# A change to a kernel

A Trainium2 kernel in raw Bass. Each change is traced through the code before it is run; then its result is given, and at the end why.

## The inputs

From the reference program:

~~~python
D_MODEL = 1024
BATCH = 1
SEQ = 512
DEPTH = 1
N_META = 16
BLOCK = 128
N_PAD = BLOCK - N_META
EPS = 1e-6
N_BRANCH = 4
SB_DIM = 64
SB_HEADS = D_MODEL // 128
SB_W = SB_HEADS * SB_DIM
RET_QK = 64
RET_V = 128
RET_HEADS = D_MODEL // 256
RET_QK_W = RET_HEADS * RET_QK
RET_V_W = RET_HEADS * RET_V
RW_DIM = 64
RW_HEADS = D_MODEL // 128
RW_W = RW_HEADS * RW_DIM
RW_W_LORA = 64
RW_A_LORA = 64
RW_V_LORA = 32
RW_G_LORA = 128
RW_IN = 3 * RW_W + RW_W_LORA + RW_A_LORA + RW_G_LORA
RW_LN_EPS = 64e-5
SW_DIM = 64
SW_QH = D_MODEL // 128
SW_KVH = SW_QH // 4
SW_G = SW_QH // SW_KVH
SW_Q_W = SW_QH * SW_DIM
SW_KV_W = SW_KVH * SW_DIM
WINDOW = 128
D_FF = 4 * D_MODEL
IN_SIZES = (SB_W, SB_W, SB_W,
            RET_QK_W, RET_QK_W, RET_V_W, RET_V_W,
            RW_IN,
            SW_Q_W, SW_KV_W, SW_KV_W,
            N_BRANCH * D_MODEL)
N_IN = 3 * SB_W + 2 * RET_QK_W + 2 * RET_V_W + RW_IN + SW_Q_W + 2 * SW_KV_W + N_BRANCH * D_MODEL
def setup_inputs(seed: int = 0) -> dict:
    key = jax.random.key(seed)
    keys = list(jax.random.split(key, 40))
    f32 = jnp.float32
    D = D_MODEL
    def nrm(shape, scale):
        return jax.random.normal(keys.pop(), shape, f32) * scale
    def gain(shape):
        return 1.0 + nrm(shape, 0.05)
    return {
        'x': nrm((BATCH, SEQ, D), 1.0),
        'meta': nrm((N_META, D), 1.0),
        'norm1_g': gain((DEPTH, D)),
        'w_in': nrm((DEPTH, D, N_IN), D ** -0.5),
        'rw_mu': jax.random.uniform(keys.pop(), (DEPTH, RW_IN), f32),
        'rw_w0': jax.random.uniform(keys.pop(), (DEPTH, RW_W), f32, -6.0, -1.0),
        'rw_w2': nrm((DEPTH, RW_W_LORA, RW_W), 0.5 * RW_W_LORA ** -0.5),
        'rw_a0': nrm((DEPTH, RW_W), 0.5),
        'rw_a2': nrm((DEPTH, RW_A_LORA, RW_W), 0.5 * RW_A_LORA ** -0.5),
        'rw_g2': nrm((DEPTH, RW_G_LORA, RW_W), RW_G_LORA ** -0.5),
        'rw_kk': 1.0 + nrm((DEPTH, RW_W), 0.1),
        'rw_ka': 1.0 + nrm((DEPTH, RW_W), 0.1),
        'rw_rk': nrm((DEPTH, RW_HEADS, RW_DIM), 0.1),
        'rw_ln_g': gain((DEPTH, RW_W)),
        'rw_ln_b': nrm((DEPTH, RW_W), 0.02),
        'rw_v0': nrm((DEPTH - 1, RW_W), 0.5),
        'rw_v1': nrm((DEPTH - 1, D, RW_V_LORA), D ** -0.5),
        'rw_v2': nrm((DEPTH - 1, RW_V_LORA, RW_W), 0.5 * RW_V_LORA ** -0.5),
        'sw_qn_g': gain((DEPTH, SW_DIM)),
        'sw_kn_g': gain((DEPTH, SW_DIM)),
        'sw_sink': nrm((DEPTH, SW_QH), 0.5),
        'p_sb': nrm((DEPTH, SB_W, D), SB_W ** -0.5),
        'p_ret': nrm((DEPTH, RET_V_W, D), RET_V_W ** -0.5),
        'p_rw': nrm((DEPTH, RW_W, D), RW_W ** -0.5),
        'p_sw': nrm((DEPTH, SW_Q_W, D), SW_Q_W ** -0.5),
        'w_o': nrm((DEPTH, D, D), D ** -0.5),
        'norm2_g': gain((DEPTH, D)),
        'w_up': nrm((DEPTH, D, D_FF), D ** -0.5),
        'w_down': nrm((DEPTH, D_FF, D), 0.5 * D_FF ** -0.5),
    }
def setup_inputs(seed=0):
    import zlib
    import numpy as np
    out = dict(_drawn_inputs(seed))
    spreads = {}
    factors = {'rw_w2': 8.0,
     'rw_kk': 2.827,
     'rw_ln_g': 4.39,
     'rw_ln_b': 8.0,
     'sw_qn_g': 8.0,
     'sw_kn_g': 8.0,
     'sw_sink': 8.0,
     'norm2_g': 2.855}
    for name, (base, spread) in spreads.items():
        noise = np.random.default_rng([zlib.crc32(name.encode()), seed]).standard_normal(out[name].shape)
        drawn = base * np.exp(spread * noise) if base else spread * noise
        out[name] = __import__('jax').numpy.asarray(drawn.astype(out[name].dtype))
    for name, factor in factors.items():
        out[name] = (out[name] * factor).astype(out[name].dtype)
    return out
~~~

## The kernel

This version passes the check below. Parts that the changes do not touch are left out, as marked.

~~~python
from contextlib import ExitStack
import numpy as np
import concourse.bass as bass
from concourse import mybir
ALU = mybir.AluOpType
ACT = mybir.ActivationFunctionType
AX = mybir.AxisListType
F32 = mybir.dt.float32
F32R = mybir.dt.float32r
P = 128
D = 1024
KD = D // P
# ... lines 13 to 15 left out
MB = 32
# ... lines 17 to 21 left out
HD = 64
SBH = 8
RWH = 8
RETH = 4
SWH = 8
CH = 64
NCHUNK = 1 + T // CH
# ... lines 29 to 70 left out
JOB_NO = {j: n for n, j in enumerate(JOBS)}
# ... lines 72 to 92 left out
for _n, _j in enumerate(JOBS):
# ... lines 94 to 103 left out
PIECES = [(n, i, k) for n, j in enumerate(JOBS) for k in [2 if j[0] in ("aq", "ak", "bq", "bk", "bg", "dq", "dk", "gate", "rgate") else 1]
          for i in range(k)]
FIRST_PIECE = {n: i for i, (n, part, _) in enumerate(PIECES) if part == 0}
SPILL_NO = {n: i for i, n in enumerate(n for n, j in enumerate(JOBS) if j[0] in SPILLED)}
assert all(UNIT_NO[units_of(j)[0]] % 2 == 0 for j in JOBS if j[0] in ("av", "bv", "wo"))
def pack_weights(w_in, p_sb, p_ret, p_rw, p_sw, w_o, w_up, w_down):
    ps = (p_sb, p_ret, p_rw, p_sw)
    out = np.empty((NU, P, UW), np.float32)
    for n, u in enumerate(UNITS):
# ... lines 113 to 120 left out
def constants():
# ... lines 122 to 124 left out
    cs, ct = i[:, None] % CH, np.arange(CH)[None, :]
# ... lines 126 to 130 left out
    start[[0] + [MB + CH * k for k in range(T // CH)]] = 0
# ... lines 132 to 166 left out
def build(nc, x, meta, weights, lora, consts, params, out):
    with ExitStack() as ctx:
# ... lines 169 to 190 left out
        at = [region]
# ... lines 192 to 196 left out
        at = [region]
# ... lines 198 to 214 left out
        at = [mix_at]
        KT = place("rw_k_tok", [P, T], at=at)
        BT = place("rw_b_tok", [P, T], at=at)
        VT = place("rw_v_tok", [P, T], at=at)
        FK = place("rw_wz", [P, RWH, 2, HD], at=at)
        AM = place("rw_scores", [P, RWH, 4, CH], at=at)
        XX = place("rw_x", [P, RWH, CH], at=at)
        TT = place("rw_t", [P, RWH, CH], at=at)
        C1 = place("rw_c1", [P, RWH, CH], at=at)
        MM = place("rw_m", [P, 2, RWH, CH], at=at)
# ... lines 225 to 227 left out
        at = [max(at[0], prep_end)]
        stage = place("stage", [P, 2, L], at=at)
        at = [mix_at]
        post = {k: place("rwp_" + k, [P, T], at=at) for k in ("sq", "rs", "bon")}
        top = SBUF_END - 4 * (2 * T + KD * T + KD * T + 2 * 4 * T)
        at = [top]
# ... lines 234 to 241 left out
        at = [sb_at]
# ... lines 243 to 252 left out
        at = [top - 4 * (2 * T + 2 * L + T) - 32]
# ... lines 254 to 260 left out
        at = [region]
# ... lines 262 to 272 left out
        at = [region]
# ... lines 274 to 280 left out
        at = [max(at[0], ret_end)]
# ... lines 282 to 291 left out
        at = [region]
# ... lines 293 to 299 left out
        pst = ctx.enter_context(nc.psum_tensor("pst", [P, 8, 512], F32))
# ... lines 301 to 307 left out
        def sem(name):
            return ctx.enter_context(nc.semaphore(name))
# ... lines 310 to 314 left out
        lo_ready = sem("lo_ready")
        dense_done = sem("dense_done")
        dve_step, act_step, pool_step = sem("dve_step"), sem("act_step"), sem("pool_step")
        rs_ready = sem("rs_ready")
        hn_ready = sem("hn_ready")
        ht_done = sem("ht_done")
        hhi_ready = sem("hhi_ready")
        hlo_ready = sem("hlo_ready")
        par_ready = sem("par_ready")
        zeros_ready, cbuf_zeroed = sem("zeros_ready"), sem("cbuf_zeroed")
        c_copied, c_mixed = sem("c_copied"), sem("c_mixed")
        wa_tanh, sg_tanh, sg_ready = sem("wa_tanh"), sem("sg_tanh"), sem("sg_ready")
        lora_done, lora_act = sem("lora_done"), sem("lora_act")
        kkr_ready, kksq_ready, kksum_done, kkclamped, rn_ready = (
            sem("kkr_ready"), sem("kksq_ready"), sem("kksum_done"), sem("kkclamped"), sem("rn_ready"))
        lg_ready, e_ready, rw_elem = sem("lg_ready"), sem("e_ready"), sem("rw_elem")
        tok_done, tok_act, tok_dve = sem("tok_done"), sem("tok_act"), sem("tok_dve")
        am_done, am_ready = sem("am_done"), sem("am_ready")
        m_ready = [sem("m_ready0"), sem("m_ready1")]
        c1_done = [sem("c1_done0"), sem("c1_done1")]
        c1_copied = [sem("c1_copied0"), sem("c1_copied1")]
# ... lines 336 to 342 stand in the diff
        post_done, postc_ready, postq_ready, postv_done, postr_ready = (
            sem("post_done"), sem("postc_ready"), sem("postq_ready"), sem("postv_done"), sem("postr_ready"))
        yf_ready, yh_ready, yl_ready = sem("yf_ready"), sem("yh_ready"), sem("yl_ready")
        merged_ready = sem("merged_ready")
        spill_copied = sem("spill_copied")
        spill_out = [sem("spill_out0"), sem("spill_out1")]
        gates_in, ret_qk_in, sw_in = sem("gates_in"), sem("ret_qk_in"), sem("sw_in")
        ret_g_in, ret_v_in = sem("ret_g_in"), sem("ret_v_in")
        out_done = sem("out_done")
        job_out = {k: sem(k + "_out") for k in
                   ("aq", "ak", "av", "gate", "proj", "wo", "up", "down")}
        gate_tanh = sem("gate_tanh")
        sb_diag_zeroed, sb_kmd_ready, sb_vmd_ready = sem("sb_diag_zeroed"), sem("sb_kmd_ready"), sem("sb_vmd_ready")
        zm_done, zm_ln, zm_sp, zm_arg, zm_a = (
            sem("zm_done"), sem("zm_ln"), sem("zm_sp"), sem("zm_arg"), sem("zm_a"))
        z_done, z_ln, z_sp, z_spm, z_cs, z_arg, z_a, z_am, o_done = (
            sem("z_done"), sem("z_ln"), sem("z_sp"), sem("z_spm"), sem("z_cs"), sem("z_arg"),
            sem("z_a"), sem("z_am"), sem("o_done"))
        sb_used = sem("sb_used")
        rg_tanh, rqd_ready, rsz_zeroed = sem("rg_tanh"), sem("rqd_ready"), sem("rsz_zeroed")
        rkt_done, rkd_ready, rs_done, rsc_ready, rkv_done, rstate, ro_done, ro_ready = (
# ... lines 364 to 377 left out
        def C(name, lo=0, hi=None, rows=P):
            a, n = CONST_AT[name]
            return cst[0:rows, a + lo:a + (n if hi is None else hi)]
        def PAR(name, t):
            a, _ = PARAM_AT[name]
# ... lines 383 to 388 left out
        def four(row):
            return row.rearrange("p (h d) -> p h d", h=4)
        def halves(row):
            return row.rearrange("p (a b) -> p a b", a=2)
# ... lines 393 to 402 left out
            if kind == "down":
                half, (c, kk) = a, b
                return job_out["down"], 4 * (2 * half + c) + 4
            return job_out[kind], kind_no(n) + 1
        def diag23(tile):
            return tile[:, SB_COL[2] - P:SB_N].rearrange("p (a b) -> p a b", a=2)[:, :, P:2 * P]
        def chunks_of(b):
            if b == 0:
                return [(slice(0, MB), 0, MB)]
            return [(slice(CH * i, CH * i + CH), MB + P * (b - 1) + CH * i, CH) for i in range(2)]
        def norm2_psum(b, k):
            return pst[:, 4 + 2 * (b % 2) + k // 4, P * (k % 4):P * (k % 4) + P]
        def down_bank(c, blk):
            return (4 if c == 0 else 0) + blk
        def all_out(kind, job):
            return emptied(JOB_NO[job])
        YSW_STEPS = NB
        br_order = [BRANCH_RW, BRANCH_SB, BRANCH_RET, BRANCH_SW]
        def y_count(br):
            return 4 * br_order.index(br)
# ... lines 423 to 428 stand in the diff
        block = ctx.enter_context(nc.Block())
        def run_after_rw(pieces, jobs, f):
            def g(name, *a):
                if name in f:
                    f[name](*a)
            g("reload_early")
            g("sb_prep")
            g("sb_keys")
            g("sb_z", 0)
            jobs(NB)
            g("sb_meta", 0)
            jobs(NB + 2)
            g("sb_values")
            for h in range(SBH):
                g("sb_mask", h)
                g("sb_sums", h)
                pieces(SB_FILL[h][0])
                g("sb_arg", h)
                if h + 1 < SBH:
                    g("sb_z", h + 1)
# ... lines 449 to 503 left out
        def _(sp):
# ... lines 505 to 525 left out
        def _(pool):
# ... lines 527 to 570 left out
            def pieces(k):
                for _ in range(k):
# ... lines 573 to 583 left out
            def level_mask(b, l):
                n, m = rw_blocks[b][0], chunks_of(b)[0][2]
                step = level0[b] + l
                for g in range(2):
                    if l == 0:
                        pool.wait_ge(am_ready, 4 * b + 2 * g + 2)
                    if step >= 2:
                        pool.wait_ge(x_ready[g], step - 1)
                    nc.gpsimd.tensor_tensor(
                        MM[0:n, step % 2, 4 * g:4 * g + 4, 0:m], AM[0:n, 4 * g:4 * g + 4, 2, 0:m],
                        C("levels", CH * l, CH * l + m, n).unsqueeze(1).broadcast_to([n, 4, m]),
# ... lines 595 to 610 left out
        def _(act):
# ... lines 612 to 617 left out
            def high(upto_unit):
                while units[0] < min(upto_unit, NU):
# ... lines 620 to 623 left out
                    nc.scalar.activation(w_hi[:, u % W_SLOTS, :], raw[:, u % RAW_SLOTS, :], ACT.Copy)\
# ... lines 625 to 637 left out
            for k in range(KD):
                act.wait_ge(ht_done, k + 1)
                A(h_hi[:, k, MB:L], pst[:, 2 + k % 4, :], ACT.Copy, scale=PAR("norm1_g", k)).then_inc(hhi_ready, 1)
                A(h_hi[:, k, 0:MB], pst[:, 6 + k % 2, 0:MB], ACT.Copy, scale=PAR("norm1_g", k)).then_inc(hhi_ready, 1)
# ... lines 642 to 646 left out
            def c_copy(i):
# ... lines 648 to 651 left out
                A(halves(cbuf[:, i % 3, 1:L + 1]), pair(job_slot(n)), ACT.Copy).then_inc(c_copied, 1)
# ... lines 653 to 679 left out
            def pieces(k):
                for _ in range(k):
# ... lines 682 to 688 left out
            def spill_job(n):
# ... lines 690 to 694 left out
                func, scale, rows, to = ACT.Copy, 1.0, P, spill[kind]
                if kind == "bk" or kind == "dk":
                    src, n_ = pair(s), L
                    buf_in = halves(buf)
                    dst = to[:, a, :] if kind == "bk" else to
                else:
                    n_ = T
                    if kind == "rgate":
                        func, scale, dst = ACT.Tanh, 0.5, to[:, b, :]
                    elif kind in ("bv", "dv"):
                        n_ = 2 * P if kind == "bv" else P
                        cols = slice(n_ * a, n_ * a + n_)
                        if b:
                            dst = to[:, b - 1, cols]
                        else:
                            rows, dst = MB, spill[kind + "m"][:, cols]
                    else:
                        dst = to[:, a, :]
                    src, buf_in = one[0:rows, 0:n_], buf[0:rows, 0:n_]
# ... lines 714 to 716 left out
                act.dma_start(dst, buf[0:rows, 0:n_]).then_inc(spill_out[i % 2], 16)
# ... lines 718 to 731 left out
            def job(n):
                kind, a, b = JOBS[n]
                s = job_slot(n)
                one, two = pst[:, 2 * s, :], pair(s)
# ... lines 736 to 740 left out
                if kind == "aq":
                    A(sb_q[:, a, :], one, ACT.Copy, scale=float(HD) ** -0.5).then_inc(job_out[kind], 1)
                elif kind == "ak":
                    A(halves(sb_k[:, a, :]), two, ACT.Copy).then_inc(job_out[kind], 1)
                elif kind == "gate":
                    i = kind_no(n)
                    act.wait_ge(job_out["proj"], i + 1)
                    A(gate_t[:, b, :], one, ACT.Copy).then_inc(job_out[kind], 1)
# ... lines 749 to 789 left out
            def sb_end(grp):
                for t in (2 * grp, 2 * grp + 1):
# ... lines 792 to 795 left out
                    A(y_hi[:, t, :], pst[:, 1 + 2 * (t % 2), :], ACT.Copy).then_inc(yh_ready, 1)
# ... lines 797 to 801 left out
            def ret_out(b):
                if b:
                    act.wait_ge(ro_done, b)
                    A(ro[:, :, P * (b - 1):P * b], pst[:, 7 if b % 2 else 1, :].rearrange("p (h i) -> p h i", h=RETH),
                      ACT.Copy).then_inc(ro_ready, 1)
# ... lines 807 to 811 left out
            def ret_norm(h):
# ... lines 813 to 819 left out
                A(y_hi[:, h, :], ro[:, h, :], ACT.Copy).then_inc(yh_ready, 1)
# ... lines 821 to 836 left out
            def sw_keys():
                act.wait_ge(dn_ready, 1)
                act.wait_ge(ro_done, NB)
                for kv in range(2):
                    own, other = slice(HD * kv, HD * kv + HD), slice(HD - HD * kv, P - HD * kv)
# ... lines 842 to 852 left out
            def sw_turn(i):
                act.wait_ge(dpt_done, i + 1)
                A(dpt[:, i % 2, 0, :], pst[:, 1, :], ACT.Copy).then_inc(dpt_act, 1)
            def sw_out(i):
# ... lines 857 to 859 left out
                if i < YSW_STEPS:
                    A(ysw[:, 2 * kv:2 * kv + 2, P * b:P * b + P], o, ACT.Copy).then_inc(ysw_ready, 1)
# ... lines 862 to 865 left out
                A(y_hi[:, 2 * kv:2 * kv + 2, P * b:P * b + P], o, ACT.Copy).then_inc(yh_ready, 1)
                if i == YSW_STEPS:
                    act.wait_ge(ysw_ready, YSW_STEPS)
                    A(y_hi[:, :, 0:P * b], ysw[:], ACT.Copy).then_inc(yh_ready, 1)
# ... lines 870 to 872 left out
            def merge_tile(k):
# ... lines 874 to 876 left out
                A(h_hi[:, k, 0:T], merged[:, k, :], ACT.Copy, scale=0.5).then_inc(m_hi, 1)
# ... lines 878 to 884 left out
            def norm2_turn(b):
                for k in range(KD):
                    if k % 4 == 0:
                        act.wait_ge(h2t_done, 2 * b + k // 4 + 1)
                    A(h_hi[:, k, P * b:P * b + P], norm2_psum(b, k), ACT.Copy, scale=PAR("norm2_g", k))\
                        .then_inc(h2hi_ready, 1)
            c_copy(0)
            c_copy(1)
            act.wait_ge(c_mixed, 1)
            A(WA[0:HD, :], WA[0:HD, :], ACT.Tanh).then_inc(wa_tanh, 1)
            act.wait_ge(c_mixed, 2)
            A(SG[:], SG[:], ACT.Tanh, scale=0.5).then_inc(sg_tanh, 1)
            act.wait_ge(par_ready, 3)
            for t in range(4):
                rw_prep(t)
            nc.scalar.preload_act_table_set("exp_and_others")
            pieces(RW_PREP_FILL[1])
            for b, (n, c0) in enumerate(rw_blocks):
                m = chunks_of(b)[0][2]
                act.wait_ge(tok_done, 4 * b + 1)
                A(FK[0:n, :, 0, :], pst[0:n, 4, :].rearrange("p (h d) -> p h d", h=RWH), ACT.Copy).then_inc(tok_act, 1)
                act.wait_ge(tok_done, 4 * b + 2)
                A(VT[0:n, :], pst[0:n, 5, :], ACT.Copy).then_inc(tok_act, 1)
                fill = RW_FILL[b]
                pieces(fill["score"])
# ... lines 910 to 921 stand in the diff
                for ci, (_, col, _) in enumerate(chunks_of(b)):
                    act.wait_ge(yy_done, 2 * (b - 1) + ci + 1)
                    A(KR[:, :, 0, col:col + CH], four(pst[:, 6 + ci, 0:256]), ACT.Copy).then_inc(yy_copied, 1)
            nc.scalar.preload_act_table_set("natural_log_exp_and_others")
            def post_square(t):
                act.wait_ge(postc_ready, t + 1)
                A(post["sq"][:], KR[:, t, 0, MB:L], ACT.Square).then_inc(postq_ready, 1)
            post_square(0)
            for t in range(4):
                act.wait_ge(postv_done, t + 1)
                link(A(post["rs"][:], pst[:, 7 - 4 * (t % 2), :], ACT.Ln, scale=1.0 / HD, bias=RW_LN_EPS))
                A(post["rs"][:], post["rs"][:], ACT.Exp, scale=-0.5).then_inc(postr_ready, 1)
                if t < 3:
                    post_square(t + 1)
                pieces(RW_NORM_FILL[t])
                act.wait_ge(yf_ready, t + 1)
                A(y_hi[:, t, :], KR[:, t, 0, MB:L], ACT.Copy).then_inc(yh_ready, 1)
            run_after_rw(pieces, jobs, dict(
                sb_meta=sb_meta, sb_z=sb_z, sb_arg=sb_arg, sb_end=sb_end, ret_gate=ret_gate, ret_out=ret_out,
                ret_square=ret_square, ret_norm=ret_norm, sw_square=sw_square, sw_norm=sw_norm, sw_keys=sw_keys, sw_values=sw_values,
# ... lines 942 to 944 left out
        def _(dve):
# ... lines 946 to 951 left out
            for i, b in enumerate(list(range(NB - 1)) + [NB, NB - 1]):
# ... lines 953 to 956 left out
            a, _ = PARAM_AT["rw_w0"]
            V.tensor_scalar(half_wa[:], par[:, a:a + 8], 0.5, None, ALU.mult).then_inc(par_ready, 1)
            a, _ = PARAM_AT["rw_ka"]
            V.tensor_scalar(one_minus_ka[:], par[:, a:a + 4], -1.0, 1.0, ALU.mult, ALU.add).then_inc(par_ready, 1)
# ... lines 961 to 971 left out
            def c_mix(i, dst):
# ... lines 973 to 975 left out
                V.scalar_tensor_tensor(out=dst, in0=cdif[:], scalar=PAR("rw_mu", PHASE_C[i][1]), in1=cur,
                                       op0=ALU.mult, op1=ALU.add).then_inc(c_mixed, 1)
# ... lines 978 to 981 left out
            V.tensor_scalar(SG[:], SG[:], 1.0, 0.5, ALU.add, ALU.mult).then_inc(sg_ready, 1)
            for t in range(4):
# ... lines 984 to 992 left out
                link(V.tensor_scalar(LAM, LAM, 1.0, -0.5 * float(np.exp(-0.5)), ALU.add, ALU.mult))
                link(V.tensor_tensor_scan(LG, C("scan_keep"), LAM, 0.0, ALU.mult, ALU.add))
                V.tensor_tensor(LGX, LG, LAM, ALU.subtract).then_inc(lg_ready, 1)
                dve.wait_ge(lora_act, 2 * t + 2)
                link(V.tensor_scalar(AA, AA, 1.0, 0.5, ALU.add, ALU.mult))
                link(V.tensor_scalar(T1, AA, PAR("rw_ka", t), one_minus_ka[:, t:t + 1], ALU.mult, ALU.add))
# ... lines 999 to 1005 left out
                V.tensor_copy(GC[:, t, 1:NCHUNK], E1[:, MB:L].rearrange("p (c s) -> p c s", s=CH)[:, :, CH - 1])
# ... lines 1007 to 1014 left out
            def pieces(k):
                for _ in range(k):
# ... lines 1017 to 1023 left out
            def job(n):
# ... lines 1025 to 1029 left out
                if kind == "av":
                    cols = slice(2 * P * a, 2 * P * a + 2 * P)
# ... lines 1032 to 1036 left out
                elif kind == "proj":
# ... lines 1038 to 1041 left out
                    if a == br_order[0]:
                        V.scalar_tensor_tensor(out=merged[:, b, :], in0=gate_t[:, b, :], scalar=1.0, in1=one,
                                               op0=ALU.add, op1=ALU.mult).then_inc(job_out[kind], 1)
                    else:
                        V.scalar_tensor_tensor(out=gtmp[:, b % 2, :], in0=gate_t[:, b, :], scalar=1.0, in1=one,
                                               op0=ALU.add, op1=ALU.mult).then_inc(job_out[kind], 1)
                        dve.wait_ge(job_out[kind], kind_no(n) + 1)
                        V.tensor_tensor(merged[:, b, :], merged[:, b, :], gtmp[:, b % 2, :], ALU.add)\
                            .then_inc(merged_ready, 1)
                elif kind == "wo":
                    dve.wait_ge(x2_in, 16)
                    dst = x2[:, b, 2 * P * a:2 * P * a + 2 * P]
                    V.tensor_tensor(dst, pst[:, 2 * s, 0:2 * P], dst, ALU.add).then_inc(job_out[kind], 1)
# ... lines 1055 to 1061 left out
                elif kind == "down":
                    c, kk = b
                    if kk == FH // 2 - 1:
                        dve.wait_ge(dense_done, n + 1)
                        for blk in range(NB):
                            dst = x2[:, blk, T * c:T * c + T]
                            V.tensor_tensor(dst, pst[:, down_bank(c, blk), :], dst, ALU.add)\
                                .then_inc(job_out["down"], 1)
            def sb_keys():
                dve.wait_ge(sb_diag_zeroed, 1)
                dve.wait_ge(*all_out("ak", ("ak", 3, 0)))
                for h in range(SBH):
                    r = slice(HD * (h % 2), HD * (h % 2) + HD)
                    V.tensor_copy(sb_kmd[r, h // 2, MB * (h % 4):MB * (h % 4) + MB], sb_k[r, h // 2, 0:MB])\
                        .then_inc(sb_kmd_ready, 1)
            def sb_meta(grp):
                dve.wait_ge(zm_ln, grp + 1)
                V.scalar_tensor_tensor(out=sb_sm[:], in0=pst[:, 7, :], scalar=0.0, in1=sb_em[:], op0=ALU.max,
                                       op1=ALU.add).then_inc(zm_sp, 1)
            def sb_z(h):
                dve.wait_ge(z_ln, h + 1)
                V.scalar_tensor_tensor(out=sb_s[:, 0:T], in0=pst[:, 4, :], scalar=0.0, in1=sb_e[h % 2][:, 0:T],
                                       op0=ALU.max, op1=ALU.add)
                V.scalar_tensor_tensor(out=halves(sb_s[:, T:SB_N]), in0=pst[:, 5:7, 0:3 * P], scalar=0.0,
                                       in1=halves(sb_e[h % 2][:, T:SB_N]), op0=ALU.max, op1=ALU.add).then_inc(z_sp, 1)
            def sb_sums(h):
# ... lines 1088 to 1092 left out
                link(V.tensor_tensor(sb_cs[:, c2 + P:c2 + 2 * P], sb_s[:, c2 + P:c2 + 2 * P], sb_s[:, SB_COL[3]:SB_N],
                                     ALU.add))
                link(V.tensor_tensor(sb_cs[:, c1 + P:c2], sb_s[:, c1 + P:c2], sb_cs[:, c2:c2 + 2 * P], ALU.add))
                V.tensor_tensor(sb_cs[:, P:T], sb_s[:, P:T], sb_cs[:, c1:c2], ALU.add).then_inc(z_cs, 1)
# ... lines 1097 to 1101 left out
            def ret_gate():
# ... lines 1103 to 1109 left out
                V.scalar_tensor_tensor(out=rg[:], in0=rth[:], scalar=1.0, in1=rg[:], op0=ALU.add, op1=ALU.mult)
            def ret_scores(b):
                n = P if b else MB
                dve.wait_ge(rkt_done, b + 1)
                V.tensor_tensor(rkd[0:n], pst[0:n, 4, 0:2 * P].rearrange("p (h d) -> p h d", h=RETH),
                                C("ret_kdec" if b else "ret_kdec_meta", rows=n).unsqueeze(2).broadcast_to([n, RETH, HD]),
# ... lines 1116 to 1122 left out
            def ret_out(b):
                if b < NB:
# ... lines 1125 to 1129 left out
                    for h in range(RETH):
                        r = slice(HD * (h % 2), HD * (h % 2) + HD)
                        V.scalar_tensor_tensor(out=rsz[r, h, :], in0=rsz[r, h, :], scalar=RET_CHUNK_DECAY[h],
                                               in1=pst[r, 4, 2 * P + P * (h // 2):3 * P + P * (h // 2)],
                                               op0=ALU.mult, op1=ALU.add).then_inc(rstate, 1)
# ... lines 1135 to 1149 left out
            def sw_keys():
                dve.wait_ge(dn_ready, 1)
                dve.wait_ge(ro_done, NB)
                for kv in range(2):
                    own = slice(HD * kv, HD * kv + HD)
                    V.tensor_copy(dk2[own, kv, :], dk[own, :]).then_inc(dk2_own, 1)
            def sw_scores(i):
# ... lines 1157 to 1162 left out
                for j in range(4):
                    slope = 2.0 ** (-8.0 * (4 * kv + j + 1) / SWH)
                    V.scalar_tensor_tensor(out=sc[:, j, MB:w], in0=C("sw_bias", MB if b else MB + P, MB + 2 * P),
                                           scalar=slope, in1=pst[:, 4 + j % 2, 2 * P * (j // 2):2 * P * (j // 2) + w - MB],
                                           op0=ALU.mult, op1=ALU.add)
                for par_ in range(2):
                    last = V.tensor_tensor(sc[:, par_:4:2, 0:MB],
                                           pst[:, 6 + par_, 0:2 * MB].rearrange("p (h m) -> p h m", h=2),
                                           C("sw_bias", 0, MB).unsqueeze(1).broadcast_to([P, 2, MB]), ALU.add)
# ... lines 1172 to 1177 left out
                V.tensor_tensor(st[:, 2, :], st[:, 0, :], sink, ALU.add).then_inc(dmx_ready, 1)
            def sw_probs(i):
# ... lines 1180 to 1182 left out
                link(V.tensor_tensor(st[:, 3, :], st[:, 1, :], st[:, 2, :], ALU.add))
# ... lines 1184 to 1193 left out
            def sw_out(i):
# ... lines 1195 to 1197 left out
                ts, cols = slice(2 * kv, 2 * kv + 2), slice(P * b, P * b + P)
# ... lines 1199 to 1221 left out
            for b, (n, c0) in enumerate(rw_blocks):
                m = chunks_of(b)[0][2]
                dve.wait_ge(tok_done, 4 * b + 3)
                V.tensor_copy(KT[0:n, :], pst[0:n, 6, :]).then_inc(tok_dve, 1)
                dve.wait_ge(tok_done, 4 * b + 4)
                V.tensor_copy(BT[0:n, :], pst[0:n, 7, :]).then_inc(tok_dve, 1)
                for g in range(2):
                    for par_ in range(2):
                        dve.wait_ge(am_done, 4 * b + 2 * g + par_ + 1)
                        V.tensor_tensor(
                            AM[0:n, 4 * g + par_:4 * g + 4:2, :, 0:m],
                            pst[0:n, 4 + 2 * g + par_, :].rearrange("p (h q c) -> p h q c", h=2, q=4)[:, :, :, 0:m],
                            four(C("rw_mask", rows=n))[:, :, 0:m].unsqueeze(1).broadcast_to([n, 2, 4, m]),
                            ALU.mult).then_inc(am_ready, 1)
                idb = C("ident_chunk", 0, m, n).unsqueeze(1).broadcast_to([n, 4, m])
                for l in range(levels_of[b]):
                    for g in range(2):
                        hs = slice(4 * g, 4 * g + 4)
                        step = level0[b] + l
                        last_level = l == levels_of[b] - 1
                        added = x_ready[g] if last_level else x_added[g]
                        if l == 0:
                            dve.wait_ge(m_ready[g], step + 1)
                            V.tensor_tensor(XX[0:n, hs, 0:m], MM[0:n, step % 2, hs, 0:m], idb, ALU.add)\
# ... lines 1246 to 1262 stand in the diff
                        c = 2 * b - 1 + ci if b else 0
                        bank = 4 + 2 * g + ci
                        dve.wait_ge(mn_done, 2 + 4 * (b - 1) + 2 * g + ci + 1 if b else g + 1)
                        gcb = GC[:, ts, c:c + 1].broadcast_to([P, 2, HD])
                        nps = pst[:, bank, 256:384].rearrange("p (h d) -> p h d", h=2)
                        if b == 0:
                            V.tensor_tensor(QQ[:, 1, ts, :], nps, gcb, ALU.mult).then_inc(q_ready if g else mn_ready, 1)
                            continue
                        rr = KR[:, ts, 1, col:col + CH]
                        V.tensor_tensor(rr, rr, pst[:, bank, 0:128].rearrange("p (h d) -> p h d", h=2), ALU.add)
                        V.tensor_tensor(MD[:, ci, ts, :], pst[:, bank, 128:256].rearrange("p (h d) -> p h d", h=2),
                                        C("ident_chunk").unsqueeze(1).broadcast_to([P, 2, HD]), ALU.add)
                        V.tensor_tensor(NG[:, ci, ts, :], nps, gcb, ALU.mult).then_inc(mn_ready, 1)
                if b == 0:
                    dve.wait_ge(q_ready, 1)
                    continue
                for ci in range(2):
                    c = 2 * b - 1 + ci
                    if c == NCHUNK - 1:
                        continue
# ... lines 1283 to 1285 left out
                    link(V.tensor_tensor(nxt, four(pst[:, 4 + ci, 0:256]),
                                         GC[:, :, c:c + 1].broadcast_to([P, 4, HD]), ALU.mult))
                    V.tensor_tensor(nxt, nxt, NG[:, ci], ALU.add).then_inc(q_ready, 1)
                    dve.wait_ge(q_ready, c + 1)
            def post_center(t):
                dve.wait_ge(post_done, 3 * t + 1)
                V.scalar_tensor_tensor(out=KR[:, t, 0, MB:L], in0=pst[:, 4 - 3 * (t % 2), :], scalar=-1.0 / HD,
                                       in1=KR[:, t, 0, MB:L], op0=ALU.mult, op1=ALU.add).then_inc(postc_ready, 1)
            post_center(0)
            for t in range(4):
# ... lines 1296 to 1302 left out
                link(V.tensor_scalar(y, y, PAR("rw_ln_g", t), PAR("rw_ln_b", t), ALU.mult, ALU.add))
                link(V.tensor_tensor(y, y, post["bon"][:], ALU.add))
# ... lines 1305 to 1317 left out
        def _(pe):
# ... lines 1319 to 1321 left out
            def product3(out, terms, first=True, final=True):
                for i, ((lh, ll), (rh, rl)) in enumerate(terms):
                    M(out, lh, rh, start=(first and i == 0), stop=False)
# ... lines 1325 to 1333 left out
            def feature_job(job, cols, part=0, parts=1):
# ... lines 1335 to 1337 left out
                for i, (c0, c1) in enumerate(cols):
# ... lines 1339 to 1391 left out
            def pieces(k):
                for _ in range(k):
# ... lines 1394 to 1399 left out
            def job(n, part, parts):
# ... lines 1401 to 1406 left out
                elif kind in ("av", "bv", "dv"):
                    s = job_begin(n)
                    r, toks = (P, slice(MB + P * (b - 1), MB + P * b)) if b else (MB, slice(0, MB))
# ... lines 1410 to 1418 left out
                elif kind == "proj":
# ... lines 1420 to 1422 left out
                    ws = [slice(2 * P * k + P * (b % 2), 2 * P * k + P * (b % 2) + P) for k in range(4)]
                    product3(pst[:, 2 * s, :], [((w_hi[:, us, ws[k]], w_lo[:, us, ws[k]]), (y_hi[:, k, :], y_lo[:, k, :]))
                                                for k in range(4)]).then_inc(dense_done, 1)
                elif kind == "wo":
                    s = job_begin(n)
                    us = u % W_SLOTS
                    toks = slice(P * b, P * b + P)
# ... lines 1430 to 1447 left out
                elif kind == "down":
# ... lines 1449 to 1454 left out
                    for j in range(2):
                        f = 2 * kk + j
                        ws = slice(T * j, T * j + T)
                        for blk in range(NB):
                            o = pst[:, down_bank(c, blk), :]
                            toks = slice(P * blk, P * blk + P)
# ... lines 1461 to 1464 left out
            def sb_rows(h):
                return slice(HD * (h % 2), HD * (h % 2) + HD)
# ... lines 1467 to 1474 left out
            SB_AT = [(4, 0), (5, 0), (6, 0), (6, 2 * P)]
            def sb_z(h):
# ... lines 1477 to 1479 left out
                for kb in range(NB):
                    bank, c = SB_AT[kb]
                    last = M(pst[:, bank, c:c + T - P * kb], sb_k[r, h // 2, MB + P * kb:MB + P * kb + P],
                             sb_q[r, h // 2, P * kb:T], start=(kb < 3), stop=True, skip_group_check=(kb == 3))
                last.then_inc(z_done, 1)
            def sb_arg(h):
                pe.wait_ge(z_cs, h + 1)
                for kb in range(NB):
                    bank, c = SB_AT[kb]
                    w = SBW[kb]
                    last = M(pst[:, bank, c:c + w], C("suffix"), sb_s[:, SB_COL[kb]:SB_COL[kb] + w], start=False,
                             stop=True, skip_group_check=True)
                    if kb < 3:
                        rhs = (sb_s if kb == 2 else sb_cs)[:, SB_COL[kb + 1]:SB_COL[kb + 1] + w - P]
                        last = M(pst[:, bank, c + P:c + w], C("neg_ones"), rhs, start=False, stop=True,
# ... lines 1495 to 1505 left out
            def sb_o(h):
# ... lines 1507 to 1513 left out
                bank = 1 + 2 * (t % 2)
                for kb in range(NB):
                    last = M(pst[r, bank, P * kb:T], sb_v[:, kb, HD * h:HD * h + HD],
# ... lines 1517 to 1526 left out
            def ret_scores(b):
                n, c0 = rw_blocks[b]
                toks = slice(c0, c0 + n)
# ... lines 1530 to 1537 left out
                if b:
                    if b > 1:
                        pe.wait_ge(rsc_ready, 2 * (b - 1))
                    for h in range(RETH):
                        r = slice(HD * (h % 2), HD * (h % 2) + HD)
# ... lines 1543 to 1545 left out
            def ret_out(b):
                n, c0 = rw_blocks[b]
# ... lines 1548 to 1580 left out
            def sw_scores(i):
# ... lines 1582 to 1590 left out
                for j in range(4):
                    h = 4 * kv + j
                    r = slice(HD * (h % 2), HD * (h % 2) + HD)
# ... lines 1594 to 1598 left out
                for j in range(4):
                    h = 4 * kv + j
                    r = slice(HD * (h % 2), HD * (h % 2) + HD)
# ... lines 1602 to 1604 left out
            def sw_turn(i):
# ... lines 1606 to 1611 left out
                for j in range(4):
                    p_ = dsc[:, i % 2, j, :]
                    c = slice(P * j, P * j + P)
# ... lines 1615 to 1619 left out
            def sw_out(i):
# ... lines 1621 to 1628 left out
                vc = slice(HD * kv, HD * kv + HD)
                o = [pst[HD * par_:HD * par_ + HD, 6, P:3 * P].rearrange("p (t q) -> p t q", t=2) for par_ in range(2)]
                def pick(which, par_):
                    return dpt[:, i % 2, which, :].rearrange("p (t s q) -> p s t q", t=2, s=2)[:, par_]
                for par_ in range(2):
                    M(o[par_], dv[:, b, vc], pick(0, par_), start=True, stop=True)
                if b:
                    for par_ in range(2):
                        M(o[par_], dv[:, b - 1, vc], pick(1, par_), start=False, stop=True, skip_group_check=True)
                for t in range(2):
                    for par_ in range(2):
                        last = M(o[par_][:, t], dvmd[:, kv, 2 * t + par_, :], dpmt[:, i % 2, :], start=False, stop=True,
                                 skip_group_check=True)
                last.then_inc(do_done, 1)
            def norm2_turn(b):
                pe.wait_ge(h2n_ready, b + 1)
                if b >= 2:
                    pe.wait_ge(h2lo_ready, KD * (b - 1))
                for k in range(KD):
                    last = nc.tensor.transpose(norm2_psum(b, k), h2n[:, b, P * k:P * k + P], ident)
                    if k % 4 == 3:
                        last.then_inc(h2t_done, 1)
# ... lines 1651 to 1656 stand in the diff
                chunks = chunks_of(b)
                m = chunks[0][2]
                for q, tile in enumerate((lambda t: KR[:, t, 0, toks], lambda t: RV[:, t, toks],
                                          lambda t: KH[:, t, toks], lambda t: BH[:, t, toks])):
                    if b >= 1:
                        pe.wait_ge(mn_ready, 1 + 4 * (b - 1))
                        pe.wait_ge(q_ready, min(2 * b - 1, NCHUNK - 1))
                    if q == 2 and b >= 2:
                        pe.wait_ge(yy_copied, 2 * (b - 1))
                    for t in range(4):
                        last = nc.tensor.transpose(pst[0:n, 4 + q, P * t:P * t + P], tile(t), ident)
                    last.then_inc(tok_done, 1)
                fill = RW_FILL[b]
                pe.wait_ge(tok_act, 2 * b + 2)
                pe.wait_ge(tok_dve, 2 * b + 2)
                for g in range(2):
                    for ab, keys in ((0, KH), (1, BH)):
                        for t in (2 * g, 2 * g + 1):
                            for par_ in range(2):
                                r = slice(HD * par_, HD * par_ + HD)
                                o = 256 * (t % 2) + 128 * ab
                                for rows, col, _ in chunks:
                                    last = M(pst[rows, 4 + 2 * g + par_, o:o + 128]
                                             .rearrange("p (a c) -> p a c", a=2)[:, :, 0:m],
                                             keys[r, t, col:col + m], KR[r, t, :, col:col + m], start=True, stop=True)
                                if ab == 1 and t % 2:
                                    last.then_inc(am_done, 1)
                    if g == 0:
                        pieces(fill["score"])
                for l in range(levels_of[b]):
                    step = level0[b] + l
# ... lines 1688 to 1727 stand in the diff
                                     slice(HD * (2 * t + par_), HD * (2 * t + par_) + HD))
                                    for ci, (rows, _, _) in enumerate(chunks) for par_ in range(2)]
                        if b:
                            for bank, rows, out_rows, h, hc in quarters:
                                M(pst[out_rows, bank, cc:cc + CH], FK[rows, h, 0, :], AM[rows, h, 3, :],
                                  start=True, stop=True)
                            for bank, rows, out_rows, h, hc in quarters:
                                M(pst[out_rows, bank, 128 + cc:128 + cc + HD], FK[rows, h, 0, :], BT[rows, hc],
                                  start=True, stop=True)
                        for bank, rows, out_rows, h, hc in quarters:
                            M(pst[out_rows, bank, 256 + cc:256 + cc + HD], KT[rows, hc], VT[rows, hc],
                              start=True, stop=False)
                        for bank, rows, out_rows, h, hc in quarters:
                            last = M(pst[out_rows, bank, 256 + cc:256 + cc + HD], BT[rows, hc], FK[rows, h, 1, :],
                                     start=False, stop=True)
                            if t % 2 and h % 2:
                                last.then_inc(mn_done, 1)
                    pieces(fill["end" if g else "mn"])
                if b == 0:
                    continue
                pe.wait_ge(mn_ready, 1 + 4 * b)
                for ci, (_, col, _) in enumerate(chunks):
                    c = 2 * b - 1 + ci
                    pe.wait_ge(q_ready, c)
                    if c < NCHUNK - 1:
                        for t in range(4):
                            for par_ in range(2):
                                r = slice(HD * par_, HD * par_ + HD)
                                last = M(pst[r, 4 + ci, HD * t:HD * t + HD], MD[r, ci, t, :], QQ[r, c % 2, t, :],
                                         start=True, stop=True)
                        last.then_inc(qn_done, 1)
                    if ci == 0:
                        for t in range(4):
                            for own in range(2):
                                for cj, (rows, _, _) in enumerate(chunks):
                                    for par_ in range(2):
                                        h = 2 * t + par_
                                        dst = pst[HD * par_:HD * par_ + HD, 6 + cj, CH * t:CH * t + CH]
                                        if own:
                                            last = M(dst, FK[rows, h, 1, :], AM[rows, h, 3, :], start=False, stop=True,
                                                     skip_group_check=True)
                                        else:
                                            M(dst, VT[rows, HD * h:HD * h + HD], AM[rows, h, 1, :], start=(t == 0),
# ... lines 1771 to 1773 left out
                    for t in range(4):
                        for par_ in range(2):
                            r = slice(HD * par_, HD * par_ + HD)
                            last = M(pst[r, 6 + ci, CH * t:CH * t + CH], QQ[r, c % 2, t, :], KR[r, t, 1, col:col + CH],
# ... lines 1778 to 1826 left out
~~~

## The check

Each version is built for the chip and then run in the instruction-level simulator with its race detector on. The run must end, and the outputs must be finite and agree with the reference within bounds. A version can fail by a data race, a semaphore race, a deadlock, NaN or inf, wrong values, a read of memory that it has not written, or a refusal by the build. The simulator fills memory that was never written with NaN and refuses most reads of bytes that still belong to an earlier tile.

## Change 1, to the kernel above

~~~diff
--- before.py
+++ after.py
@@ -336,7 +336,9 @@
         u_done = [sem("u_done0"), sem("u_done1")]
         x_added = [sem("x_added0"), sem("x_added1")]
         x_ready = [sem("x_ready0"), sem("x_ready1")]
-        f_done, f_copied, wz_done, wz_ready = sem("f_done"), sem("f_copied"), sem("wz_done"), sem("wz_ready")
+        f_done, wz_done = sem("f_done"), sem("wz_done")
+        f_copied = [sem("f_copied0"), sem("f_copied1")]
+        wz_ready = [sem("wz_ready0"), sem("wz_ready1")]
         mn_done, mn_ready = sem("mn_done"), sem("mn_ready")
         qn_done, q_ready, yi_done = sem("qn_done"), sem("q_ready"), sem("yi_done")
         yy_done, yy_copied = sem("yy_done"), sem("yy_copied")
@@ -423,6 +425,16 @@
         def y_free(br):
             n = br_order.index(br)
             return JOB_NO[("proj", br_order[n - 1], KD - 1)] + 1
+        def turned(b):
+            if b == 0:
+                return [(slice(0, MB), slice(0, MB))]
+            return [(slice(CH * i, CH * i + CH), slice(CH - CH * i, P - CH * i)) for i in range(2)]
+        def by_parity(b, g):
+            first = 4 * g
+            return [(slice(0, rw_blocks[b][0]), slice(0, rw_blocks[b][0]), slice(first, first + 4, 2), slice(0, 4, 2))] + \
+                   [(to, at_, slice(first + 1, first + 4, 2), slice(1, 4, 2)) for to, at_ in turned(b)]
+        def out_rows_of(b, h):
+            return [at_ if h % 2 else to for to, at_ in turned(b)]
         rw_blocks = [(MB, 0)] + [(P, MB + P * b) for b in range(NB)]
         levels_of = [LEVELS - 1] + [LEVELS] * NB
         level0 = [sum(levels_of[:b]) for b in range(NB + 1)]
@@ -910,12 +922,19 @@
                 for l in range(levels_of[b]):
                     for g in range(2 if l else 0):
                         act.wait_ge(c1_done[g], level0[b] - b + l)
-                        A(C1[0:n, 4 * g:4 * g + 4, 0:m], four(pst[0:n, 4 + 2 * g, 0:256])[:, :, 0:m], ACT.Copy)\
-                            .then_inc(c1_copied[g], 1)
+                        for to, at_, hs, js in by_parity(b, g):
+                            last = A(C1[to, hs, 0:m], four(pst[at_, 4 + 2 * g, 0:256])[:, js, 0:m], ACT.Copy)
+                        last.then_inc(c1_copied[g], 1)
                     pieces(fill["c1"][l] + fill["tu"][l])
-                for g in range(2):
-                    act.wait_ge(f_done, 2 * b + g + 1)
-                    A(FK[0:n, 4 * g:4 * g + 4, 1, :], four(pst[0:n, 4 + 2 * g, 0:256]), ACT.Copy).then_inc(f_copied, 1)
+                act.wait_ge(f_done, 2 * b + 1)
+                for to, at_, hs, js in by_parity(b, 0):
+                    last = A(FK[to, hs, 1, :], four(pst[at_, 4, 0:256])[:, js], ACT.Copy)
+                last.then_inc(f_copied[0], 1)
+                act.wait_ge(wz_done, 2 * b + 2)
+                for to, at_, hs, js in by_parity(b, 1):
+                    last = A(FK[to, hs, :, :], pst[at_, 7, :].rearrange("p (h a d) -> p h a d", h=4, a=2)[:, js],
+                             ACT.Copy)
+                last.then_inc(wz_ready[1], 1)
                 pieces(fill["f"] + fill["wz"] + fill["mn"] + fill["end"])
                 if b == 0:
                     continue
@@ -1246,17 +1265,24 @@
                                 .then_inc(added, 1)
                         else:
                             dve.wait_ge(u_done[g], step - b)
-                            V.tensor_tensor(XX[0:n, hs, 0:m], XX[0:n, hs, 0:m],
-                                            four(pst[0:n, 5 + 2 * g, 0:256])[:, :, 0:m], ALU.add).then_inc(added, 1)
+                            for to, at_, hp, js in by_parity(b, g):
+                                last = V.tensor_tensor(XX[to, hp, 0:m], XX[to, hp, 0:m],
+                                                       four(pst[at_, 5 + 2 * g, 0:256])[:, js, 0:m], ALU.add)
+                            last.then_inc(added, 1)
                         if last_level:
                             dve.wait_ge(x_ready[g], step + 1)
                             continue
                         dve.wait_ge(x_added[g], step - b + 1)
                         V.transpose(TT[0:n, hs, 0:m], XX[0:n, hs, 0:m]).then_inc(x_ready[g], 1)
-                for g in range(2):
-                    dve.wait_ge(wz_done, 2 * b + g + 1)
-                    V.tensor_copy(FK[0:n, 4 * g:4 * g + 4, :, :],
-                                  pst[0:n, 5 + 2 * g, :].rearrange("p (h a d) -> p h a d", h=4, a=2)).then_inc(wz_ready, 1)
+                dve.wait_ge(f_done, 2 * b + 2)
+                for to, at_, hs, js in by_parity(b, 1):
+                    last = V.tensor_copy(FK[to, hs, 1, :], four(pst[at_, 6, 0:256])[:, js])
+                last.then_inc(f_copied[1], 1)
+                dve.wait_ge(wz_done, 2 * b + 1)
+                for to, at_, hs, js in by_parity(b, 0):
+                    last = V.tensor_copy(FK[to, hs, :, :],
+                                         pst[at_, 5, :].rearrange("p (h a d) -> p h a d", h=4, a=2)[:, js])
+                last.then_inc(wz_ready[0], 1)
                 for g in range(2):
                     ts = slice(2 * g, 2 * g + 2)
                     for ci, (_, col, _) in enumerate(chunks_of(b)):
@@ -1651,6 +1677,9 @@
             pieces(RW_PREP_FILL[0])
             kksum(3)
             pieces(RW_PREP_FILL[1])
+            def places(b, g):
+                return [(rows, out_rows_of(b, h)[ci], h) for t in (2 * g, 2 * g + 1)
+                        for ci, (rows, _, _) in enumerate(chunks_of(b)) for h in (2 * t, 2 * t + 1)]
             pe.wait_ge(rw_elem, 4)
             for b, (n, c0) in enumerate(rw_blocks):
                 toks = slice(c0, c0 + n)
@@ -1688,40 +1717,36 @@
                     for g in range(2 if l else 0):
                         pe.wait_ge(m_ready[g], step + 1)
                         pe.wait_ge(x_ready[g], step)
-                        for h in range(4 * g, 4 * g + 4):
+                        for rows, out_rows, h in places(b, g):
                             o = CH * (h % 4)
-                            for rows, _, _ in chunks:
-                                last = M(pst[rows, 4 + 2 * g, o:o + m], MM[rows, step % 2, h, 0:m],
-                                         TT[rows, h, 0:m], start=True, stop=True)
+                            last = M(pst[out_rows, 4 + 2 * g, o:o + m], MM[rows, step % 2, h, 0:m],
+                                     TT[rows, h, 0:m], start=True, stop=True)
                         last.then_inc(c1_done[g], 1)
                     pieces(fill["c1"][l])
                     for g in range(2 if l else 0):
                         pe.wait_ge(c1_copied[g], step - b)
-                        for h in range(4 * g, 4 * g + 4):
+                        for rows, out_rows, h in places(b, g):
                             o = CH * (h % 4)
-                            for rows, _, _ in chunks:
-                                last = M(pst[rows, 5 + 2 * g, o:o + m], C1[rows, h, 0:m], XX[rows, h, 0:m],
-                                         start=True, stop=True)
+                            last = M(pst[out_rows, 5 + 2 * g, o:o + m], C1[rows, h, 0:m], XX[rows, h, 0:m],
+                                     start=True, stop=True)
                         last.then_inc(u_done[g], 1)
                     pieces(fill["tu"][l])
                 for g in range(2):
                     pe.wait_ge(x_ready[g], level0[b] + levels_of[b])
-                    for h in range(4 * g, 4 * g + 4):
-                        for rows, _, _ in chunks:
-                            last = M(pst[rows, 4 + 2 * g, HD * (h % 4):HD * (h % 4) + HD], AM[rows, h, 0, 0:m],
-                                     VT[rows, HD * h:HD * h + HD], start=True, stop=True)
+                    for rows, out_rows, h in places(b, g):
+                        last = M(pst[out_rows, 4 + 2 * g, HD * (h % 4):HD * (h % 4) + HD], AM[rows, h, 0, 0:m],
+                                 VT[rows, HD * h:HD * h + HD], start=True, stop=True)
                     last.then_inc(f_done, 1)
                 pieces(fill["f"])
                 for g in range(2):
-                    pe.wait_ge(f_copied, 2 * b + g + 1)
-                    for h in range(4 * g, 4 * g + 4):
-                        for rows, _, _ in chunks:
-                            last = M(pst[rows, 5 + 2 * g, P * (h % 4):P * (h % 4) + P].rearrange("p (a d) -> p a d", a=2),
-                                     XX[rows, h, 0:m], FK[rows, h, :, :], start=True, stop=True)
+                    pe.wait_ge(f_copied[g], b + 1)
+                    for rows, out_rows, h in places(b, g):
+                        last = M(pst[out_rows, 5 + 2 * g, P * (h % 4):P * (h % 4) + P].rearrange("p (a d) -> p a d", a=2),
+                                 XX[rows, h, 0:m], FK[rows, h, :, :], start=True, stop=True)
                     last.then_inc(wz_done, 1)
                 pieces(fill["wz"])
                 for g in range(2):
-                    pe.wait_ge(wz_ready, 2 * b + g + 1)
+                    pe.wait_ge(wz_ready[g], b + 1)
                     for t in (2 * g, 2 * g + 1):
                         cc = HD * (t % 2)
                         quarters = [(4 + 2 * g + ci, rows, slice(HD * par_, HD * par_ + HD), 2 * t + par_,
~~~

### Trace

1. Hunks in order.
 - Semaphores: `f_copied` and `wz_ready` become pairs indexed by g.
 - Helpers: `turned`, `by_parity` and `out_rows_of` are added.
 - ACT: the C1 copy splits by head parity. ACT keeps the F copy of g=0 (bank 4) and gains the WZ copy of g=1 (bank 7).
 - DVE: the XX add splits by parity. DVE gains the F copy of g=1 (bank 6) and keeps the WZ copy of g=0 (bank 5).
 - PE: `places` is added, and the C1, U, F and WZ products write `out_rows` instead of `rows`.

2. Row maps. For b=0, `turned` gives [(0:32, 0:32)], so nothing moves. For b≥1 it gives [(0:64, 64:128), (64:128, 0:64)]. `places(1,0)` yields, for t=0:
 - ci=0: (0:64 → 0:64, h=0), (0:64 → 64:128, h=1);
 - ci=1: (64:128 → 64:128, h=0), (64:128 → 0:64, h=1).
 
 Then t=1 gives the same four with h=2 and 3. Does the reader undo this? `by_parity(1,0)` takes heads 0 and 2 over 0:128 straight. For heads 1 and 3 it sends `at_`=64:128 to `to`=0:64, and the reverse. Chunk 0 of head 1 lies at 64:128 and returns to 0:64. The values match. For g=1 the heads are 4, 6 and 5, 7 with js 0, 2 and 1, 3; o is `CH * (h % 4)`, so the columns match too.

3. Operand legality. The split add has `XX[to, hp, 0:m]` in SBUF and `four(pst[at_, 5 + 2 * g, 0:256])` in PSUM, so there is one SBUF tensor input and one PSUM input. The equal-quadrant rule in the Trainium skill's VectorE page concerns two SBUF inputs, so it does not apply. The copies have a single input. Shapes: C1 is [64, 2, 64] on both sides; FK is [64, 2, 2, 64] against `(h a d)` picked by js, also [64, 2, 2, 64]. Partition starts are 0 and 64. All legal.

4. Counts. PE increments `f_done` twice per block. ACT waits 2b+1 (g=0) and DVE waits 2b+2 (g=1). `f_copied[g]` rises once per block and PE waits b+1. PE then increments `wz_done` twice; DVE waits 2b+1 for bank 5 and ACT 2b+2 for bank 7. `wz_ready[g]` rises once per block and PE waits b+1. At b=0 the values are 1, 2, 1, 1, 2; at b=2 they are 5, 6, 5, 6 with b+1=3. Each new pair has one incrementing engine per semaphore, which closes any question of mixed increments.

5. FK ordering. DVE writes `FK[to, hs, 1, :]` for g=1, PE reads it in the WZ product, and ACT overwrites it after `wz_done` ≥ 2b+2. The chain DVE → `f_copied[1]` → PE → `wz_done` → ACT is complete. Group 0 runs the other way, through `f_copied[0]` and `wz_done` ≥ 2b+1. The following products wait on `wz_ready[g]` before writing banks 4+2g and 5+2g, so bank 7 is not overwritten under ACT's read.

6. Could the moved ACT wait deadlock? ACT formerly reached `pieces(fill["f"] + ...)` after its F copies; it now first waits for `wz_done` ≥ 2b+2. PE runs `pieces(fill["f"])` before issuing WZ, so PE must get through those pieces without ACT's matching pieces. Whether that needs a conversion or an emptied slot that ACT supplies late depends on the fill table and the bodies of `pieces`, which are left out. The printed lines show no certain cycle.

7. PSUM accumulation bits. Each product in these four stages has `start=True, stop=True`, so each output is overwritten and no open group loses its bits. This closes values but says nothing about simultaneous writes.

8. Which row tile writes which bank and quadrant? The stationary and moving operands sit on `rows`, which selects the row group; `out_rows` selects the column group. Before the change, rows 0:64 wrote PSUM 0:64 and rows 64:128 wrote 64:128, so the two row tiles met only in different quadrants of a bank.

 After the change, take C1 at b=1, g=0, l=1, bank 4:
 - second matmul: row tile 0 → partitions 64:128, columns 64:128;
 - third matmul: row tile 64 → partitions 64:128, columns 0:64;
 - first and fourth both write 0:64, from row tile 0 and row tile 64.
 
 The columns are disjoint, but the bank and quadrants are the same.

9. Does anything order the second and third? The loop body is a bare `M(...)` per place; only the last matmul carries `.then_inc(c1_done[g], 1)`, and no `pe.wait_ge` stands between places. Can PE order close it? The Trainium skill's TensorE page says that matmuls on non-conflicting tiles run concurrently, starting about 4 ns apart, and start and complete in program order. That is not mutual exclusion: their streams overlap. The Trainium skill's PSUM page states that different row tiles may not access the same bank at the same time, that software must synchronise them, and that two such writes in one bank and quadrant raise a collision or give silently wrong sums. So the question does not close; it is a PSUM bank conflict.

10. Contrast with neighbours. The scores use bank `4 + 2 * g + par_`, with row tile `r` chosen by `par_`. The `quarters` use bank `4 + 2 * g + ci`, with rows chosen by ci. The yy products use bank `6 + cj`. Each sends different row tiles to different banks wherever quadrants would overlap. The new stages alone mix them. U (banks 5 and 7), F (4 and 6) and WZ (5 and 7) repeat the pattern, for every b≥1. Block 0 has one chunk and is clean.

11. Weighing. Mapping, shapes, counts and FK ordering hold. The possible stall in step 6 rests on hidden lines. The row-tile conflict is present on every schedule, first at the level products of block 1, where values would otherwise be right. The forecast is that the race detector reports two unordered TensorE writes to one PSUM bank. The remaining doubt is whether the simulator treats TensorE's own queue order as sufficient.

Verdict before the run: it fails with a data race (chance of passing: 25 in 100).

### Result

The version failed with a data race.

~~~text
PsumBankConflict: PSUM bank conflict (core 0): PE WRITE(pst) and the earlier PE WRITE(pst) both use PSUM bank 4, partitions 64-95, and nothing orders them: the earlier instruction is PE instruction #1178 and engine PE is only synchronized with PE instructions through #1164. PSUM collision: two Tensor Engine matmuls from different row tiles (stationary operands at SBUF partitions 0 and 64, tiling mode 64x64) write the same PSUM bank quadrant (partitions 64-127 and 64-127) without ordering. The PE array runs different row tiles of one tiling mode concurrently; on trn2 this is NRT error 1004 (PSUM_COLLISION) at 4 or more fp32 columns per matmul and silently wrong sums at 1-2 columns.
Prior Instruction I-5828 :  PE Matmult out=[dt.float32@pst_set+264256:[[4096, 64], [1, 64]]] in=[dt.float32@rw_t_95_set+64:[[512, 64], [1, 64]], dt.float32@rw_m_97_set+64:[[1024, 64], [1, 64]]] start_tensor_calc=True stop_tensor_calc=True tile_size=(64, 64) tile_position=(0, 64) 
Current Instruction I-5829 :  PE Matmult out=[dt.float32@pst_set+264192:[[4096, 64], [1, 64]]] in=[dt.float32@rw_t_95_set+32768:[[512, 64], [1, 64]], dt.float32@rw_m_97_set+65536:[[1024, 64], [1, 64]]] start_tensor_calc=True stop_tensor_calc=True tile_size=(64, 64) tile_position=(64, 64) 
~~~

## Trying a fix

Steps 8 and 9 found it: PE matmuls I-5828 and I-5829, row tiles 0 and 64, both write bank 4, partitions 64-127, with PE synchronized only through #1164. Step 10's U, F and WZ products need the same separation: one bank per head parity.

~~~diff
--- before.py
+++ after.py
@@ -924,14 +924,14 @@
                         act.wait_ge(c1_done[g], level0[b] - b + l)
                         for to, at_, hs, js in by_parity(b, g):
-                            last = A(C1[to, hs, 0:m], four(pst[at_, 4 + 2 * g, 0:256])[:, js, 0:m], ACT.Copy)
+                            last = A(C1[to, hs, 0:m], four(pst[at_, 4 + 2 * g + js.start, 0:256])[:, js, 0:m], ACT.Copy)
                         last.then_inc(c1_copied[g], 1)
                     pieces(fill["c1"][l] + fill["tu"][l])
                 act.wait_ge(f_done, 2 * b + 1)
                 for to, at_, hs, js in by_parity(b, 0):
-                    last = A(FK[to, hs, 1, :], four(pst[at_, 4, 0:256])[:, js], ACT.Copy)
+                    last = A(FK[to, hs, 1, :], four(pst[at_, 4 + js.start, 0:256])[:, js], ACT.Copy)
                 last.then_inc(f_copied[0], 1)
                 act.wait_ge(wz_done, 2 * b + 2)
                 for to, at_, hs, js in by_parity(b, 1):
-                    last = A(FK[to, hs, :, :], pst[at_, 7, :].rearrange("p (h a d) -> p h a d", h=4, a=2)[:, js],
+                    last = A(FK[to, hs, :, :], pst[at_, 6 + js.start, :].rearrange("p (h a d) -> p h a d", h=4, a=2)[:, js],
                              ACT.Copy)
                 last.then_inc(wz_ready[1], 1)
@@ -1268,5 +1268,5 @@
                             for to, at_, hp, js in by_parity(b, g):
                                 last = V.tensor_tensor(XX[to, hp, 0:m], XX[to, hp, 0:m],
-                                                       four(pst[at_, 5 + 2 * g, 0:256])[:, js, 0:m], ALU.add)
+                                                       four(pst[at_, 4 + 2 * g + js.start, 0:256])[:, js, 0:m], ALU.add)
                             last.then_inc(added, 1)
                         if last_level:
@@ -1277,10 +1277,10 @@
                 dve.wait_ge(f_done, 2 * b + 2)
                 for to, at_, hs, js in by_parity(b, 1):
-                    last = V.tensor_copy(FK[to, hs, 1, :], four(pst[at_, 6, 0:256])[:, js])
+                    last = V.tensor_copy(FK[to, hs, 1, :], four(pst[at_, 6 + js.start, 0:256])[:, js])
                 last.then_inc(f_copied[1], 1)
                 dve.wait_ge(wz_done, 2 * b + 1)
                 for to, at_, hs, js in by_parity(b, 0):
                     last = V.tensor_copy(FK[to, hs, :, :],
-                                         pst[at_, 5, :].rearrange("p (h a d) -> p h a d", h=4, a=2)[:, js])
+                                         pst[at_, 4 + js.start, :].rearrange("p (h a d) -> p h a d", h=4, a=2)[:, js])
                 last.then_inc(wz_ready[0], 1)
                 for g in range(2):
@@ -1720,5 +1720,5 @@
                         for rows, out_rows, h in places(b, g):
                             o = CH * (h % 4)
-                            last = M(pst[out_rows, 4 + 2 * g, o:o + m], MM[rows, step % 2, h, 0:m],
+                            last = M(pst[out_rows, 4 + 2 * g + h % 2, o:o + m], MM[rows, step % 2, h, 0:m],
                                      TT[rows, h, 0:m], start=True, stop=True)
                         last.then_inc(c1_done[g], 1)
@@ -1728,5 +1728,5 @@
                         for rows, out_rows, h in places(b, g):
                             o = CH * (h % 4)
-                            last = M(pst[out_rows, 5 + 2 * g, o:o + m], C1[rows, h, 0:m], XX[rows, h, 0:m],
+                            last = M(pst[out_rows, 4 + 2 * g + h % 2, o:o + m], C1[rows, h, 0:m], XX[rows, h, 0:m],
                                      start=True, stop=True)
                         last.then_inc(u_done[g], 1)
@@ -1735,5 +1735,5 @@
                     pe.wait_ge(x_ready[g], level0[b] + levels_of[b])
                     for rows, out_rows, h in places(b, g):
-                        last = M(pst[out_rows, 4 + 2 * g, HD * (h % 4):HD * (h % 4) + HD], AM[rows, h, 0, 0:m],
+                        last = M(pst[out_rows, 4 + 2 * g + h % 2, HD * (h % 4):HD * (h % 4) + HD], AM[rows, h, 0, 0:m],
                                  VT[rows, HD * h:HD * h + HD], start=True, stop=True)
                     last.then_inc(f_done, 1)
@@ -1742,5 +1742,5 @@
                     pe.wait_ge(f_copied[g], b + 1)
                     for rows, out_rows, h in places(b, g):
-                        last = M(pst[out_rows, 5 + 2 * g, P * (h % 4):P * (h % 4) + P].rearrange("p (a d) -> p a d", a=2),
+                        last = M(pst[out_rows, 4 + 2 * g + h % 2, P * (h % 4):P * (h % 4) + P].rearrange("p (a d) -> p a d", a=2),
                                  XX[rows, h, 0:m], FK[rows, h, :, :], start=True, stop=True)
                     last.then_inc(wz_done, 1)
~~~

Within each parity's bank, the two row tiles write opposite partition halves, and every reader follows through js.start. Successive stages now reuse both banks of a group, but c1_copied, x_ready, f_copied and wz_ready order each reuse after all of that group's reads. No count or column changes. The remaining risk is ACT's wait for wz_done ahead of its fill pieces, which rests on left-out lines; a pass is likely. Chance of passing: 85 in 100.

The patched version passed the check.

The run confirms the row-tile conflict and that `js.start` pairs every reader with its bank; it was not run on a chip. The patch cures the fault in C1, U, F and WZ without new waits and keeps the turned placement. It gives up separate banks for successive products, such as C1 and U, whose waits already ordered their reuse. The ACT wait before the fill pieces, a risk resting on left-out lines, did not stall the run.

## Why change 1 failed

The rule that decides is in the Trainium skill's PSUM page: matmuls from different row tiles of one tiling mode must not write one bank and quadrant unless something orders them, and disjoint columns do not help. Before the change `pst[rows, ...]` sent each row tile to its own partition half, so the two shared a bank but no quadrant.

A chip would be harmed: at 64 fp32 columns per matmul the PSUM page gives error 1004.

The trace in hindsight. The trace's forecast was right; steps 8 and 9 decided it.

Step 3, "C1 is [64, 2, 64] on both sides", is false for the straight entry, which is [128, 2, 64] for b≥1. The FK shape in the same step is false there too: it is [128, 2, 2, 64].

Step 10, "The new stages alone mix them", is false. `pst[r, 6 + ci, ...]` from `QQ[r, ...]` writes bank 6, partitions 64:128, from row tile 64, where `VT[rows, ...]` of chunk 0 wrote from row tile 0. What orders them is left out.

Step 6 rested on left-out lines. The patched version keeps that ACT wait and passed, so it does not deadlock in the simulator.

Step 11's doubt is settled: queue order was not sufficient.

To carry over. When a change moves matmul operands or outputs to other partitions or banks, list for each bank and 32-partition quadrant which row tiles write it; writes from two row tiles that nothing orders can collide, even in disjoint columns.
